# A change to a kernel

A Trainium2 kernel in Tile. Each change is traced through the code before it is run; then its result is given, and at the end why.

## The inputs

From the reference program:

~~~python
D_MODEL = 2048
BATCH = 1
SEQ = 512
DEPTH = 1
CHUNK = 64
GDN_HEAD_DIM = 128
GDN_WIDTH = D_MODEL // 2
GDN_HEADS = GDN_WIDTH // GDN_HEAD_DIM
SC_WIDTH = D_MODEL - GDN_WIDTH
GDN_CONV = 4
SC_CONV = 3
FFN_CONV = 3
N_MEM = 256
XATTN_HEADS = 4
XATTN_HEAD_DIM = D_MODEL // XATTN_HEADS
D_FF = ((8 * D_MODEL // 3 + 255) // 256) * 256
N_MIX_IN = 4 * GDN_WIDTH + 2 * GDN_HEADS + 3 * SC_WIDTH
EPS = 1e-6
kernel_name = 'hybrid_gdn_shortconv_memxattn_convffn'
_drawn_inputs = setup_inputs
def setup_inputs(seed: int = 0) -> dict:
    key = jax.random.key(seed)
    ks = jax.random.split(key, 24)
    L, D = DEPTH, D_MODEL
    out_scale = (3 * DEPTH) ** -0.5
    def normal(k, shape, std):
        return jax.random.normal(k, shape, jnp.float32) * std
    def gain(k, shape):
        return 1.0 + normal(k, shape, 0.02)
    dt = jnp.exp(jax.random.uniform(ks[6], (L, GDN_HEADS), jnp.float32,
                                    math.log(1e-3), math.log(1e-1)))
    return {
        'x': normal(ks[0], (BATCH, SEQ, D), 1.0),
        'mem': normal(ks[1], (BATCH, N_MEM, D), 1.0),
        'mix_norm': gain(ks[2], (L, D)),
        'w_mix_in': normal(ks[3], (L, D, N_MIX_IN), D ** -0.5),
        'gdn_conv': normal(ks[4], (L, GDN_CONV, 3 * GDN_WIDTH), GDN_CONV ** -0.5),
        'gdn_a_log': jnp.log(jax.random.uniform(ks[5], (L, GDN_HEADS), jnp.float32, 1.0, 16.0)),
        'gdn_dt_bias': dt + jnp.log(-jnp.expm1(-dt)),
        'gdn_out_norm': gain(ks[7], (L, GDN_HEAD_DIM)),
        'sc_conv': normal(ks[8], (L, SC_CONV, SC_WIDTH), SC_CONV ** -0.5),
        'w_mix_out': normal(ks[9], (L, D, D), D ** -0.5 * out_scale),
        'xattn_norm': gain(ks[10], (L, D)),
        'mem_norm': gain(ks[11], (L, D)),
        'w_xq': normal(ks[12], (L, D, D), D ** -0.5),
        'w_xk': normal(ks[13], (L, D, D), D ** -0.5),
        'w_xv': normal(ks[14], (L, D, D), D ** -0.5),
        'w_xo': normal(ks[15], (L, D, D), D ** -0.5 * out_scale),
        'ffn_norm': gain(ks[16], (L, D)),
        'w_ffn_up': normal(ks[17], (L, D, 2 * D_FF), D ** -0.5),
        'ffn_conv': normal(ks[18], (L, FFN_CONV, 2 * D_FF), FFN_CONV ** -0.5),
        'w_ffn_down': normal(ks[19], (L, D_FF, D), D_FF ** -0.5 * out_scale),
        'final_norm': gain(ks[20], (D,)),
    }
def setup_inputs(seed=0):
    import zlib
    import numpy as np
    out = dict(_drawn_inputs(seed))
    spreads = {}
    factors = {'mix_norm': 3.627,
     'gdn_out_norm': 24.706,
     'xattn_norm': 8.0,
     'mem_norm': 8.0,
     'ffn_norm': 21.286,
     'final_norm': 8.252}
    for name, (base, spread) in spreads.items():
        noise = np.random.default_rng([zlib.crc32(name.encode()), seed]).standard_normal(out[name].shape)
        drawn = base * np.exp(spread * noise) if base else spread * noise
        out[name] = __import__('jax').numpy.asarray(drawn.astype(out[name].dtype))
    for name, factor in factors.items():
        out[name] = (out[name] * factor).astype(out[name].dtype)
    return out
~~~

## The kernel

This version passes the check below. Parts that the changes do not touch are left out, as marked.

~~~python
from contextlib import ExitStack
import numpy as np
import concourse.bass as bass
import concourse.tile as tile
from concourse import mybir
from concourse._compat import with_exitstack
F32 = mybir.dt.float32
F32R = mybir.dt.float32r
AF = mybir.ActivationFunctionType
ALU = mybir.AluOpType
AX = mybir.AxisListType
P = 128
S = 512
D = 2048
KT = D // P
H = 8
# ... lines 17 to 19 left out
DFF = 5632
NF = DFF // P
# ... lines 22 to 26 left out
B = 32
NB = P // B
G = 2
CB = B // G
# ... lines 31 to 38 left out
M_ID, M_U, M_ADDU, M_STRU, M_BLK = range(5)
NMASK = 5
def masks():
# ... lines 42 to 48 left out
    out[:, M_BLK] = row // B == col // B
    return out
def identities():
    out = np.zeros((P // G, G, CB, B), np.float32)
    for c in range(B):
        out[:, c // CB, c % CB, c] = 1.0
    return out.reshape(P, CB * B)
@with_exitstack
def trunk(ctx: ExitStack, tc: tile.TileContext, g):
    nc = tc.nc
    cpool = ctx.enter_context(tc.tile_pool(name="cpool", bufs=1))
    tp = ctx.enter_context(tc.tile_pool(name="tp", bufs=64))
    wp = ctx.enter_context(tc.tile_pool(name="wp", bufs=3))
    sp = ctx.enter_context(tc.tile_pool(name="sp", bufs=2))
    psm = ctx.enter_context(tc.tile_pool(name="psm", bufs=3, space=bass.MemoryType.PSUM))
    psg = ctx.enter_context(tc.tile_pool(name="psg", bufs=5, space=bass.MemoryType.PSUM))
    dpool = ctx.enter_context(tc.tile_pool(name="dpool", bufs=1, space=bass.MemoryType.DRAM))
# ... lines 66 to 68 left out
    nd_d = [dpool.tile([4, 4, NB, B, B], F32, tag=f"nd_d{i}", name=f"nd_d{i}") for i in range(2)]
    xd_d = [dpool.tile([4, 4, NB, B, B], F32, tag=f"xd_d{i}", name=f"xd_d{i}") for i in range(2)]
# ... lines 71 to 73 left out
    y_d = dpool.tile([H, P, S], F32, tag="y_d", name="y_d")
    x2t_d = dpool.tile([4, P, D], F32, tag="x2t_d", name="x2t_d")
    hf_d = dpool.tile([NF // 2, 7, P, S // 2], F32, tag="hf_d", name="hf_d")
    gc_d = dpool.tile([4, H, P], F32, tag="gc_d", name="gc_d")
    uid = [0]
    def nm(s):
        uid[0] += 1
        return f"{s}_{uid[0]}"
    def T(s, dt=F32):
        return tp.tile([P, S], dt, tag="t", name=nm(s))
    def PM(s="pm"):
        return psm.tile([P, S], F32, tag="pm", name=nm(s))
    def PG(s="pg"):
        return psg.tile([P, S], F32, tag="pg", name=nm(s))
    def v4(ap):
        return ap.rearrange("p (j c) -> p j c", j=4)
# ... lines 90 to 102 left out
    def mrep(i):
        return mk[:, i : i + 1, :].broadcast_to([P, 4, P])
# ... lines 105 to 108 left out
    def wpiece(src):
        st = wp.tile([P, 1024], F32, tag="wst", name=nm("wst"), bufs=WST)
# ... lines 111 to 115 left out
        hi = wp.tile([P, 1024], F32R, tag="whi", name=nm("whi"))
        lo = wp.tile([P, 1024], F32R, tag="wlo", name=nm("wlo"))
        nc.scalar.copy(hi, st)
        nc.vector.tensor_tensor(lo, st, f(hi), op=ALU.subtract)
        return hi, lo
    def split(t, s):
        th, tl = T(s + "h", F32R), T(s + "l", F32R)
        nc.scalar.copy(th, t)
        nc.vector.tensor_tensor(tl, t, f(th), op=ALU.subtract)
        return th, tl
    def mm3(ps, wh, wl, xh, xl, first, last):
        nc.tensor.matmul(ps, wh, xh, start=first, stop=False)
        nc.tensor.matmul(ps, wh, xl, start=False, stop=False)
        nc.tensor.matmul(ps, wl, xh, start=False, stop=last)
    def mm2(ps, wh, wl, x, first, last):
        n = x.shape[1] // 2
        nc.tensor.matmul(ps, wh, x, start=first, stop=False, skip_group_check=True)
        nc.tensor.matmul(ps[:, n:], wl, x[:, :n], start=False, stop=last, skip_group_check=True)
    def mm2s(ps, hi, lo, xs, first, last):
        n = xs[0].shape[1] // 2
        for k, x in enumerate(xs):
            nc.tensor.matmul(ps, hi[:, k * P : (k + 1) * P], x, start=first and k == 0, stop=False, skip_group_check=True)
# ... lines 138 to 152 left out
    def weave(chain, wait):
        chains.append([chain, clock[0] + wait, True])
# ... lines 155 to 167 left out
    def piece():
        while order and len(ahead) < 2:
            ahead.append(wpiece(order.pop(0)))
        return ahead.pop(0)
# ... lines 172 to 177 left out
    def rsqrt_begin(ms, ps, scale, bias):
        n = ms.shape[1]
        y, t = (T(s2)[:, :n] if n >= 256 else sp.tile([P, n], F32, tag=f"rs{n}{s2}", name=nm(s2)) for s2 in ("rsy", "rst"))
        nc.scalar.activation(y, ps, AF.Ln, scale=scale, bias=bias)
        nc.scalar.activation(y, y, AF.Exp, scale=-0.5)
# ... lines 183 to 203 left out
    def add_squares(acc, x, first):
        if first:
# ... lines 206 to 215 left out
    def mem_parts(i):
        for k in range(2):
            mw = T("mw", F32R)
            sl = slice(k * NMEM, (k + 1) * NMEM)
            c = col(C_MEMN + 2 * i + k)
            nc.scalar.activation(mw[:, :NMEM], m2s[i][:, sl], AF.Identity, scale=c)
            nc.vector.scalar_tensor_tensor(mw[:, NMEM:], m2s[i][:, sl], c, f(mw)[:, :NMEM], op0=ALU.mult, op1=ALU.subtract)
            mws.append(mw)
    early, eraw = {}, {}
    def early_load(i, q, c0=0, c1=1024):
        if c0 == 0:
            eraw[q, i] = wp.tile([P, 1024], F32, tag="wst", name=nm("wst"), bufs=WST)
# ... lines 228 to 232 left out
    for _ in range(WARM):
        nc.tensor.matmul(v4(warm), onesr, onesr.unsqueeze(1).broadcast_to([P, 4, P]), start=True, stop=True)
    with tc.manual_schedule(engines={mybir.EngineType.Activation, mybir.EngineType.DVE, mybir.EngineType.SP}):
# ... lines 236 to 253 left out
        nc.scalar.activation(na, col(C_ALOG, 8), AF.Exp)
# ... lines 255 to 258 left out
    def mem_cols():
        psr = PG("psrm")
        for mt in range(2):
            for k in range(2):
                c = slice(k * NMEM + mt * P, k * NMEM + (mt + 1) * P)
# ... lines 264 to 275 left out
    def mem_halves(t):
        th = T("kth", F32R)
        nc.scalar.copy(th[:, :NMEM], t)
        nc.vector.tensor_tensor(th[:, NMEM:], t, f(th)[:, :NMEM], op=ALU.subtract)
# ... lines 280 to 282 left out
    def values(w, then, beside):
        srcs = [w[r, i] for r in range(2, KT) for i in range(2)]
        out, sums, halves_ = [], [], []
        ps = [PG("psk") for _ in range(2)]
        for i in range(2):
            for k in range(8):
                for q in range(2):
                    hi, lo = early[q, 2 * i + k // 4]
                    c = slice(k % 4 * P, (k % 4 + 1) * P)
                    mm2(ps[q], hi[:, c], lo[:, c], mws[8 * i + k], i == 0 and k == 0, i == 1 and k == 7)
        sums += ps
        def finish():
            due = halves_.pop(0) if halves_ else None
            if sums:
                halves_.append(mem_sum(sums.pop(0), False))
            if due is not None:
                out.append(mem_halves(due))
        for j in range(len(srcs)):
# ... lines 301 to 311 left out
            mm2s(ps, *ready.pop(0), mws[8 * i : 8 * i + 8], i == 0, i == 1)
            if i == 1:
                sums.append(ps)
        while sums or halves_:
# ... lines 316 to 329 left out
        nc.vector.tensor_tensor(xacc, xacc, sq, op=ALU.add)
    def mem_squares(i):
        sq = T("sq")
        nc.scalar.activation(sq, m2s[i], AF.Square)
        nc.gpsimd.dma_start(macc, sq, accum_op=ALU.add)
    HK = KT // 2
    S2 = S // 2
    LO, HI = slice(0, S2), slice(S2, S)
    def norm_x(n):
        i = n // 2 + n % 2 * HK
        nc.vector.scalar_tensor_tensor(xts[i], xts[i], col(C_MIXN + i), r0[0], op0=ALU.mult, op1=ALU.mult)
    folds = [(hd, ng, q) for hd in range(XH) for ng in range(4) for q in range(2)]
    fold_w = []
    def fold_pieces(n):
        while len(fold_w) < min(n, len(folds)):
            fold_w.append(wpiece(g["w_xo"][folds[len(fold_w)]]))
    NG = 2 * H
    wba = T("wba").rearrange("p (k n) -> p k n", k=KT)
    nc.vector.memset(wba, 0.0)
    def beside_values(j):
        if j < 6:
            load_x(2 if j else 6)
        elif j == 6:
            nc.sync.dma_start(wba[:, :, 0:NG], g["w_ba"])
        elif j == 20:
            nc.sync.dma_start(mk, g["masks"])
        if 0 < j <= 8:
            squares(2 * j - 2)
# ... lines 358 to 370 stand in the diff
    ident = mk[:, M_ID, :]
    psba = PM("psba")
    def gate_rows(m):
        for n, k in enumerate((2 * m, 2 * m + HK, 2 * m + 1, 2 * m + 1 + HK)):
            nc.tensor.matmul(psba[n * B : (n + 1) * B], wba[:, k], xts[k], start=m == 0, stop=m == 3, skip_group_check=True)
    tt = nc.vector.tensor_tensor
    tbs, uss = [], []
    def open_pool(kept, name, bufs, **more):
        stack = ctx.enter_context(ExitStack())
        kept[:] = [stack, stack.enter_context(tc.tile_pool(name=nm(name), bufs=bufs, **more))]
    def TB(s, dt=F32):
        return tbs[1].tile([P, S], dt, tag="tb", name=nm(s))
    def US(t):
        return uss[1].tile([P, 1024], F32, tag="us", name=nm(t))
    xop = {}
    def operands():
        for r in (1, 2, 3, 4, 5, 6, 7):
            xop[r] = []
    def beside(t):
        o = T("xo", F32R)
        nc.scalar.copy(o[:, LO], t)
        tt(o[:, HI], t, f(o)[:, LO], op=ALU.subtract)
        return o
    def up_prepare(xa, xb):
        xop[1].append(beside(xa[:, LO]))
        xop[2].append(beside(xb[:, LO]))
        xop[3].append(beside(xb[:, HI]))
        tc_, td = TB("tc"), TB("td")
        tt(tc_[:, LO], xa[:, HI], xa[:, LO], op=ALU.subtract)
        tt(tc_[:, HI], xb[:, HI], tc_[:, LO], op=ALU.subtract)
        tt(td[:, LO], xa[:, HI], xb[:, HI], op=ALU.subtract)
        tt(td[:, HI], xb[:, LO], tc_[:, HI], op=ALU.subtract)
        for t, left, right in ((tc_, 5, 6), (td, 7, 4)):
            xop[left].append(beside(t[:, LO]))
            xop[right].append(beside(t[:, HI]))
    def raw(src):
        t = wp.tile([P, 1024], F32, tag="wst", name=nm("wst"), bufs=WST)
        nc.sync.dma_start(t, src)
        return t
    def wsplit(t):
        hi = wp.tile([P, 1024], F32R, tag="whi", name=nm("whi"))
        lo = wp.tile([P, 1024], F32R, tag="wlo", name=nm("wlo"))
        nc.scalar.copy(hi, t)
        tt(lo, t, f(hi), op=ALU.subtract)
        return hi, lo
    def pair_loads(blocks, pos):
        w11, w12, w21, w22 = blocks
        buf = US if pos else lambda t: wp.tile([P, 1024], F32, tag="wst", name=nm(t), bufs=WST)
        s1 = buf("s1")
        if pos == 1:
            nc.gpsimd.dma_start(s1, w21)
        else:
            nc.sync.dma_start(s1, w21)
            nc.gpsimd.dma_start(s1, w22, accum_op=ALU.add)
        a11, a22, a12 = raw(w11), raw(w22), raw(w12)
        if pos == 1:
            return a11, a12, a22, s1, s1
        s3 = buf("s3")
        nc.scalar.activation(s3, a11, AF.Identity, scale=-1.0)
        nc.gpsimd.dma_start(s3, w21, accum_op=ALU.add)
        return a11, a12, a22, s1, s3
    def begin_parts(first):
        a11, a12, a22, s1, s3 = first
        first += [wsplit(a11), wsplit(a12)]
        tt(a11, s1, a11, op=ALU.subtract)
        tt(a12, a12, a11, op=ALU.subtract)
    def begin_products(first):
        px, py = PG("px"), PM("py")
        def some(ps, w, r, low, k0, k1):
            dst, src = (ps[:, HI], LO) if low else (ps, slice(0, S))
            for k in range(k0, k1):
                nc.tensor.matmul(dst, w[low][:, k * P : (k + 1) * P], xop[r][k][:, src], start=low == 0 and k == 0, stop=low == 1 and k == HK - 1, skip_group_check=True)
        bx, by = (px, first[5], 1), (py, first[6], 2)
        for args, low, k0 in ((bx, 0, 0), (bx, 1, 0), (by, 0, 0), (bx, 0, HK - 1), (bx, 1, HK - 1), (by, 1, 0), (by, 0, HK - 1), (by, 1, HK - 1)):
            some(*args, low, k0, HK if k0 else HK - 1)
        first += [px, py]
    def product(ps, w, r, first):
        mm2s(ps, *w, xop[r], first, True)
    def together(t):
        tt(t[:, LO], t[:, LO], t[:, HI], op=ALU.add)
    def quad_left(pos, blocks, first, *between):
        if pos:
            a11, a12, a22, s1, s3 = pair_loads(blocks, pos)
            w1 = wsplit(a11)
            px = PG("px")
            product(px, w1, 1, True)
        else:
            a11, a12, a22, s1, s3, w1, w2, px, py = first
        ga = T("ga")
        nc.scalar.copy(ga, px)
        if pos:
            w2 = wsplit(a12)
            py = PM("py")
            product(py, w2, 2, True)
        between[0]()
        tt(ga, py, ga, op=ALU.add)
        together(ga)
# ... lines 468 to 475 stand in the diff
        else:
            s2 = a11
        product(px, wsplit(s2), 6, False)
        gb = T("gb")
        nc.scalar.copy(gb, px)
        between[2]()
        pz = PG("pz")
        product(pz, wsplit(s1), 5, True)
        ub = T("ub")
# ... lines 485 to 494 stand in the diff
            tt(a12, a12, s2, op=ALU.subtract)
        product(pz, wsplit(a12), 3, False)
        tt(gb, pz, gb, op=ALU.add)
        if whole:
            tt(ga[:, HI], gb[:, LO], gb[:, HI], op=ALU.add)
        else:
            together(gb)
        product(px, wsplit(a22), 4, False)
        ua = T("ua")
        nc.scalar.copy(ua[:, HI], px[:, HI])
        tt(ua[:, LO], px[:, LO], ua[:, HI], op=ALU.add)
        if whole:
            tt(ua[:, HI], ub[:, LO], ub[:, HI], op=ALU.add)
        return ga, gb, ua, ub
    def nothing():
        pass
    quads = []
    for i in range(0, 8, 2):
        quads += [(40 + i, 48 + i, "ch", i), (41 + i, 49 + i, "ch", i + 1), (32 + i, 33 + i, "b", i)]
    for h in range(H):
        quads += [(4 * h, 4 * h + 1, "qk", h), (4 * h + 2, 4 * h + 3, "vz", h)]
    def mix_blocks(pos):
        ta, tb_ = quads[pos][:2]
        return [g["w_mix"][t, q] for t in (ta, tb_) for q in range(2)]
    operands()
    open_pool(tbs, "tb", 8)
    ready_at = (0, 1, 3, 5, 7, 8, 10, 12)
    with tc.manual_schedule(engines={mybir.EngineType.PE}):
        for step in range(4 * XH):
            hd, ng = divmod(step, 4)
            fold_pieces(2 * step + 2)
            if step in (5, 7):
                norm_x(step + 7)
                norm_x(step + 8)
# ... lines 529 to 535 left out
            elif step == 14:
                norm_end(begun, rmem[:, 0])
            if step == 4 * XH - 2:
                fold_pieces(2 * step + 4)
                first = list(pair_loads(mix_blocks(0), 0))
            pss = [PG("psmo") for _ in range(2)]
            for q in range(2):
                hi, lo = fold_w[2 * step + q]
                for mt in range(2):
                    for k in range(2):
# ... lines 546 to 548 left out
                        msl = slice(mt * P, (mt + 1) * P)
                        wsl = slice(k * S, (k + 1) * S)
# ... lines 551 to 553 left out
            if step == 4 * XH - 1:
                begin_parts(first)
            for mt in range(2):
                mt_t = TB("mo")
                nc.scalar.activation(mt_t, pss[mt], AF.Identity, scale=rmc[:, mt : mt + 1])
                nc.scalar.dma_start(mo_d[2 * hd + mt][:, ng * S : (ng + 1) * S], mt_t)
        begin_products(first)
# ... lines 561 to 566 left out
    def gates(ps):
        rows = T("rows")
        nc.scalar.copy(rows, ps)
        yield 0, 1.5
        pst = PG("psbt")
        for j in range(4):
            nc.tensor.transpose(v4(pst)[:, j], v4(rows)[:, j], ident)
        bat = cpool.tile([P, 4, 2 * H], F32, tag="bat", name="bat")
        nc.vector.tensor_reduce(bat, v4(pst).rearrange("p j (q n) -> p j n q", n=B)[:, :, : 2 * H], axis=AX.X, op=ALU.add)
        nc.scalar.activation(beta, bat[:, :, 0:8], AF.Exp, scale=-1.0)
# ... lines 577 to 580 left out
        nc.scalar.activation(tmp1, tmp1, AF.Exp, scale=-1.0)
        nc.scalar.activation(tmp1, tmp1, AF.Ln, bias=1.0)
        nc.vector.scalar_tensor_tensor(gr, gr, 0.0, tmp1, op0=ALU.max, op1=ALU.add)
        nc.vector.scalar_tensor_tensor(gr, gr, -1.0, rep4(na), op0=ALU.mult, op1=ALU.mult)
        yield 0.9, 8.0
# ... lines 586 to 591 left out
        nc.vector.tensor_tensor(kd, gl, gc, op=ALU.subtract)
        nc.scalar.activation(kd, kd, AF.Exp)
        nc.scalar.activation(egl, gl, AF.Exp)
        yield 0.9, 1.5
# ... lines 596 to 600 left out
    def conv(ps, acc, c, taps):
        nc.scalar.activation(acc, ps, AF.Identity, scale=col(c + taps - 1))
        for i in range(1, taps):
            nc.vector.scalar_tensor_tensor(acc[:, i:], ps[:, : S - i], col(c + taps - 1 - i), acc[:, i:], op0=ALU.mult, op1=ALU.add)
    def silu2(src, c):
        acc = T("cv")
        conv(src, acc, c, 4)
        nc.scalar.activation(src, acc, AF.Tanh, scale=0.5)
# ... lines 609 to 613 left out
    def left_tail(kind, i, a, b):
        if kind == "qk":
            keep(0, i, silu2(a, C_GCONV + i * 4))
        elif kind == "vz":
            keep(2, i, silu2(a, C_GCONV + (16 + i) * 4))
        elif kind == "b":
            tt(a, a, sc_y[i], op=ALU.mult)
            nc.scalar.dma_start(ysc_d[i], a)
    def right_tail(kind, i, a, b):
        if kind == "qk":
            keep(1, i, silu2(b, C_GCONV + (8 + i) * 4))
        elif kind == "vz":
            th = T("th")
            nc.scalar.activation(th, b, AF.Tanh, scale=0.5)
            nc.vector.scalar_tensor_tensor(b, th, 1.0, b, op0=ALU.add, op1=ALU.mult)
            keep(3, i, b)
        elif kind == "b":
            tt(b, b, sc_y[i + 1], op=ALU.mult)
            nc.scalar.dma_start(ysc_d[i + 1], b)
        else:
            tt(a, a, b, op=ALU.mult)
            y = sc_y[i] = cpool.tile([P, S], F32, tag="xacc" if i % 2 else "macc", name=nm("ysc"))
            c = C_SCONV + 3 * i
            nc.scalar.activation(y, a, AF.Identity, scale=col(c + 2))
# ... lines 638 to 641 left out
    def run_tails():
        while tails:
            right_tail(*tails.pop())
# ... lines 645 to 653 left out
    def some_parts():
        for i in range(KT // 4):
            mem_parts(i)
    for pos, (_, _, kind, i) in enumerate(quads):
        if pos == 1:
            tbs[0].close()
            open_pool(uss, "us", 4, reuse_waits="tile")
        last = pos == len(quads) - 1
        left = quad_left(pos, mix_blocks(pos) if pos else None, first, nothing, tails_and_mem if last else run_tails, nothing, some_parts if last else nothing)
        ga, _, ua, _ = quad_right(pos, left, True)
        if last:
            for n in range(KT // 4, KT // 2):
                mem_parts(n)
        left_tail(kind, i, ga, ua)
        tails.append((kind, i, ga, ua))
        if pos > 1:
            next(gate_steps, None)
    run_tails()
    uss[0].close()
    dstack = ctx.enter_context(ExitStack())
    dq = dstack.enter_context(tc.tile_pool(name="dq", bufs=8))
    def DQ(s):
        return dq.tile([P, S], F32, tag="dq", name=nm(s))
    def four(ps, lhs, rhs):
        for n in range(4):
            nc.tensor.matmul(v4(ps)[:, n], v4(lhs)[:, n], v4(rhs)[:, n], start=True, stop=True)
    def turn4(ps, t):
# ... lines 681 to 687 stand in the diff
        return d
    def load_decay(hb, j):
        gb = T("gb")
        nc.sync.dma_start(v4(gb), gc_d[j, 4 * hb : 4 * hb + 4, :].unsqueeze(0).broadcast_to([P, 4, P]))
        return gb
    def prepare_chunk(hb, j):
        i = hb, j
        H4 = slice(4 * hb, 4 * hb + 4)
        gb, k, q = load_decay(hb, j), load4("k", 1, hb, j), load4("q", 0, hb, j)
        yield 0, 9.0
        dt = at[i] = DQ("dt")
        for n in range(4):
            nc.vector.scalar_tensor_tensor(v4(dt)[:, n], v4(gb)[:, n], gc[:, j, 4 * hb + n : 4 * hb + n + 1], mk[:, M_ADDU, :], op0=ALU.subtract, op1=ALU.add)
        nc.scalar.activation(dt, dt, AF.Exp)
        pst, psk = PG("pskt"), PG("pskk")
# ... lines 703 to 709 stand in the diff
        nc.vector.tensor_scalar(ss, ss, 4.0 * EPS, None, op0=ALU.add)
        bk[i] = sp.tile([P, 4], F32, tag="bk", name=nm("bk"), bufs=8)
        nc.vector.reciprocal(bk[i], ss)
        nc.vector.tensor_tensor(bk[i], bk[i], beta[:, j, H4], op=ALU.mult)
# ... lines 714 to 722 stand in the diff
        yield 0, 1.5
        psq = PG("pskq")
# ... lines 725 to 740 stand in the diff
            src = nd_d[hb][:, :, :, i * B // 2 : (i + 1) * B // 2, :].rearrange("j n b r c -> (j n b) (r c)")
            nc.sync.dma_start(t, src.unsqueeze(1).broadcast_to([P // G, G, B * B // 2]))
            ab.append(t.rearrange("p (r c) -> p r c", c=B))
        xb = T("xb")
        nc.sync.dma_start(xb, g["idb"])
        x = xb.rearrange("p (c r) -> p c r", c=CB)
        tm = T("tm")
        yield 0, 10.0, 0
        for m in range(B - 1):
            r, n = B - 1 - m, min(m + 1, CB)
            t = tm[:, : r * n].rearrange("p (c i) -> p c i", c=n)
            am = ab[m // (B // 2)][:, m % (B // 2), m + 1 :].unsqueeze(1).broadcast_to([P, n, r])
            nc.vector.tensor_tensor(t, am, x[:, :n, m : m + 1].broadcast_to([P, n, r]), op=ALU.mult)
# ... lines 754 to 760 stand in the diff
        yield 0, 0, 0
    def solve(hb, j):
        i = hb, j
        v = vv[i] = load4("v", 2, hb, j)
        xd = T("xd")[:, : 4 * B].rearrange("p (j r) -> p j r", j=4)
        nc.sync.dma_start(xd, xd_d[hb][j].rearrange("n b c r -> (b c) n r"))
        yield 0, 5.0, 0
        pt[i] = T("pt")
        p_ = v4(pt[i])
        blk = mk[:, M_BLK, :].rearrange("p (b c) -> p b c", c=B).unsqueeze(1).broadcast_to([P, 4, NB, B])
        nc.vector.tensor_tensor(p_.rearrange("p j (b c) -> p j b c", c=B), xd.unsqueeze(2).broadcast_to([P, 4, NB, B]), blk, op=ALU.mult)
        yield 0, 8.0
        psa = PG("psa")
        turn4(psa, pt[i])
        bt = T("bt")
        nc.scalar.copy(bt, psa)
        psv = PG("psvt")
        turn4(psv, v)
        nc.vector.tensor_tensor(v4(v), v4(psv), bc(nk[i], P), op=ALU.mult)
        yield 1.0, 8.0
        gb, k, q = load_decay(hb, j), load4("k", 1, hb, j), load4("q", 0, hb, j)
        for s in (32, 64):
            pairs = [(slice(2 * a * s, (2 * a + 1) * s), slice((2 * a + 1) * s, (2 * a + 2) * s)) for a in range(P // (2 * s))]
            ps1 = PG("ps1")
            ww = T("ww")
            for ev, od in pairs:
                for n in range(4):
                    nc.tensor.matmul(v4(ps1)[od, n, ev], v4(nt[i])[ev, n, od], v4(bt)[ev, n, ev], start=True, stop=True)
            for ev, od in pairs:
                nc.scalar.copy(v4(ww)[od, :, ev], v4(ps1)[od, :, ev])
            yield 0.5, 4.0
            ps2 = PG("ps2")
            for ev, od in pairs:
                for n in range(4):
                    nc.tensor.matmul(v4(ps2)[ev, n, od], v4(ww)[od, n, ev], p_[od, n, od], start=True, stop=True)
            if s == 32:
                ev, od = pairs[0]
                for n in range(4):
                    nc.tensor.matmul(v4(ps2)[od, n, ev], p_[od, n, od], v4(ww)[od, n, ev], start=True, stop=True)
                nc.vector.tensor_tensor(v4(bt)[od, :, ev], v4(bt)[od, :, ev], v4(ps2)[od, :, ev], op=ALU.subtract)
            for ev, od in pairs:
                nc.vector.tensor_tensor(p_[ev, :, od], p_[ev, :, od], v4(ps2)[ev, :, od], op=ALU.subtract)
            yield (0.7, 4.0) if s == 32 else (0.7, 1.0, 0)
        nc.scalar.activation(gb, gb, AF.Exp)
# ... lines 805 to 807 left out
        solved[i] = True
        yield 0, 0, 0
    def recur(hb):
        st = None
        H4 = slice(4 * hb, 4 * hb + 4)
        for j in range(4):
            i = hb, j
            while i not in solved:
                yield 0, 1.0
            r = vv[i]
            if j:
                pr = PG("pr")
                four(pr, ke[i], st)
                nc.vector.tensor_tensor(r, r, pr, op=ALU.subtract)
                yield 0.9, 4.0
            pv = PG("pv")
            four(pv, pt[i], r)
            vn = T("vn")
            nc.vector.tensor_tensor(v4(vn), v4(pv), bc(bk[i], P), op=ALU.mult)
            if 0 < j < 3:
                sn = T("st")
                nc.vector.tensor_tensor(v4(sn), v4(st), bc(egl[:, j, H4], P), op=ALU.mult)
            yield 0.9, 2.5
            pso = PG("pso")
            for n in range(4):
                if j:
                    nc.tensor.matmul(v4(pso)[:, n], v4(st)[:, n], v4(qd[i])[:, n], start=True, stop=False)
                nc.tensor.matmul(v4(pso)[:, n], v4(vn)[:, n], v4(at[i])[:, n], start=j == 0, stop=True)
            if j < 3:
                pss = PG("pss")
                four(pss, kx[i], vn)
                if j:
                    nc.vector.tensor_tensor(sn, sn, pss, op=ALU.add)
                else:
                    sn = T("st")
                    nc.vector.tensor_copy(sn, pss)
                st = sn
            weave(scaled(hb, j, pso), 2.0)
            yield 2.5, 3.0
    def scaled(hb, j, pso):
        q = qq[hb, j]
        s1, o = T("s1"), T("so")
        nc.scalar.activation(s1, pso, AF.Square)
# ... lines 851 to 857 stand in the diff
        psn = PG("psn")
# ... lines 859 to 877 stand in the diff
        return t
    def out_row(n, xs):
        ps = PM("psx1")
        hi, lo = piece()
        for k in range(8):
            mm3(ps, hi[:, k * P : (k + 1) * P], lo[:, k * P : (k + 1) * P], *xs[k], k == 0, k == 7)
            place(0.69)
        return ps
    kts = []
    for n in range(KT):
        ps = PM("psk")
        for i in range(2):
            hi, lo = piece()
            for k in range(8):
                nc.tensor.matmul(ps, hi[:, k * P : (k + 1) * P], mws[8 * i + k], start=i == 0 and k == 0, stop=False, skip_group_check=True)
                place(0.23)
            for k in range(8):
                nc.tensor.matmul(ps[:, NMEM:], lo[:, k * P : (k + 1) * P], mws[8 * i + k][:, :NMEM], start=False, stop=i == 1 and k == 7, skip_group_check=True)
                place(0.12)
        kts.append(mem_out(ps))
    yp, yl = [], []
    for i in range(KT):
        if 8 <= i < 12:
            yl += [loaded(ysc_d[2 * (i - 8) + n]) for n in range(2)]
        if 9 <= i < 13:
            yp += [split(yl[2 * (i - 9) + n], "yp") for n in range(2)]
        for q in range(2):
            hi, lo = piece()
            ps = PM("pswk")
            for hh in range(2):
                dst = ps[:, hh * NMEM : (hh + 1) * NMEM]
                for k in range(4):
                    c = slice(hh * S + k * P, hh * S + (k + 1) * P)
# ... lines 911 to 918 left out
            nc.scalar.activation(wk, ps, AF.Identity, scale=col(C_XN + i))
# ... lines 920 to 930 left out
    yp = [split(loaded(y_d[h]), "yp") for h in range(H)]
# ... lines 932 to 953 left out
    def turn():
        while probs:
            j, gq, pr = probs.pop(0)
            pt4 = PG("ppt")
            for a in range(4):
                nc.tensor.transpose(v4(pt4)[:, a], v4(pr)[:, a], ident)
            for a in range(4):
                dst = slice(j * P, (j + 1) * P)
                nc.scalar.copy(pth[4 * gq + a][:, dst], v4(pt4)[:, a])
                nc.vector.tensor_tensor(ptl[4 * gq + a][:, dst], v4(pt4)[:, a], f(pth[4 * gq + a])[:, dst], op=ALU.subtract)
    for half in range(2):
        for gq in range(2):
            pss = [(PG if gq else PM)("pss") for _ in range(2)]
            for kp in range(KT // 2):
# ... lines 968 to 970 left out
                for tq in range(2):
                    tsl = slice((2 * half + tq) * P, (2 * half + tq + 1) * P)
                    for k in range(2):
                        kk = 2 * kp + k
                        xh, xl = x1p[kk]
                        wsl = slice(k * S, (k + 1) * S)
# ... lines 977 to 981 left out
            for tq in range(2):
                j = 2 * half + tq
                s3 = pss[tq].rearrange("p (h m) -> p h m", h=2)
                mx = sp.tile([P, 2], F32, tag="mx", name=nm("mx"))
                nc.vector.tensor_reduce(mx, s3, axis=AX.X, op=ALU.max)
# ... lines 987 to 989 left out
                sm = sp.tile([P, 2], F32, tag="sm", name=nm("sm"))
                for hh in range(2):
                    nc.scalar.activation(p3[:, hh], s3[:, hh], AF.Exp, bias=mx[:, hh : hh + 1], scale=rs1[:, j : j + 1], accum_out=sm[:, hh : hh + 1])
# ... lines 993 to 1011 left out
    KD = NF // 2
    up_order = [pos // 2 + pos % 2 * KD for pos in range(NF)]
    def up_blocks(pos):
        i = up_order[pos]
        return [g["w_up"][q] for q in ((i, 0), (i, 1), (NF + i, 0), (NF + i, 1))]
    turned = []
    def turn_rest():
        if turned:
            n, x1 = turned.pop()
            psT = PG("psxt")
            for j in range(4):
                nc.tensor.transpose(v4(psT)[:, j], v4(x1)[:, j], ident)
            x2t = cpool.tile([P, S], F32, tag="macc", name=nm("x2t"))
            nc.scalar.copy(x2t, psT)
            nc.scalar.dma_start(x2t_d[:, :, n * P : (n + 1) * P].rearrange("j p c -> p j c"), v4(x2t))
# ... lines 1027 to 1035 left out
    with tc.manual_schedule(engines={mybir.EngineType.PE}):
# ... lines 1037 to 1039 left out
        for idx in range(KT):
# ... lines 1041 to 1044 left out
            if idx == KT - 2:
                first = list(pair_loads(up_blocks(0), 0))
            if idx > 1:
                out_proj(0)
            turn_rest()
            out_proj(1, idx)
            if idx == KT - 1:
                begin_parts(first)
# ... lines 1053 to 1057 left out
            nc.scalar.activation(xs, x1, AF.Identity, scale=col(C_FFNN + n))
# ... lines 1059 to 1061 left out
        begin_products(first)
    A11, NS2, A12 = 2, 3, 5
    phases = ((0, 2), (2, 4), (4, 6), (6, 7))
    slots = [(ph, k, j) for ph in range(3) for k in range(KD) for j in range(2)] + [(3, k, 0) for k in range(KD)]
    store, sums, pieces, fac, fraw, held = {}, {}, {}, {}, {}, {}
# ... lines 1067 to 1082 left out
    def sum_parts(ts):
        hi = wp.tile([P, 1024], F32R, tag="whi", name=nm("whi"))
        lo = wp.tile([P, 1024], F32R, tag="wlo", name=nm("wlo"))
# ... lines 1086 to 1088 left out
        for i, t in enumerate(ts):
            sl = slice(i * n, (i + 1) * n)
            tt(lo[:, sl], t, f(hi)[:, sl], op=ALU.subtract)
        return hi, lo
    def prepare(i):
        if i >= len(slots) or i in sums:
# ... lines 1095 to 1099 left out
        elif ph == 0:
            t = block(0, 1, k)
            store[k] = halves(US("store")) if k >= KD - 4 else [T("store") for _ in range(2)]
            for dst, x, y in zip(store[k], halves(t), halves(held[0])):
                tt(dst, x, y, op=ALU.subtract)
            ts = store[k]
        elif ph == 1 and j == 0:
            held[0] = block(0, 0, k)
            ts = [held[0]]
        elif ph == 1:
            for dst, y in zip(store[k], halves(held[0])):
                tt(dst, dst, y, op=ALU.subtract)
            ts = store[k]
        elif ph == 2 and j == 0:
            ts = [block(1, 0, k)]
        elif ph == 3 and k % 2 == 0:
# ... lines 1116 to 1123 left out
        sums[i] = ts
    def make(i):
        prepare(i)
        prepare(i + 1)
        if i < len(slots) and i not in pieces:
            pieces[i] = sum_parts(sums.pop(i))
    def add_block():
        if adding:
            k = adding.pop(0)
# ... lines 1133 to 1135 left out
    def unit_conv(u, t):
        cv = T("ucv")
        cc = C_FCONV + 3 * t
        nc.scalar.activation(cv, u, AF.Identity, scale=col(cc + 2))
# ... lines 1140 to 1152 left out
    def up_half(pos, uu, gate):
        i, k = up_order[pos], pos // 2
        cv = unit_conv(uu, NF + i)
        if pos % 2 == 0:
            h1[:] = [cpool.tile([P, S], F32, tag="macc", name=nm("h1"))]
# ... lines 1158 to 1160 left out
        tt(gate, gate, cv, op=ALU.mult)
# ... lines 1162 to 1164 left out
    def unit_sums(pos, gate, n):
        k = pos // 2
        a, b = h1[0], gate
        if n == 0:
            s21 = cpool.tile([P, 2, NMEM], F32, tag="rmem", name=nm("s21"))
            s43 = cpool.tile([P, S], F32, tag="xacc", name=nm("s43"))
            sums4[:] = [s21, s43]
            tt(s21[:, 1], a[:, HI], b[:, HI], op=ALU.add)
            tt(s21[:, 0], a[:, LO], s21[:, 1], op=ALU.subtract)
            return
        s21, s43 = sums4
        tt(s43[:, HI], a[:, HI], a[:, LO], op=ALU.subtract)
        tt(s43[:, LO], b[:, LO], s21[:, 0], op=ALU.add)
        nc.scalar.dma_start(hf_d[k, 3:5].rearrange("f p s -> p f s"), s21)
        nc.scalar.dma_start(hf_d[k, 0:2].rearrange("f p s -> p f s"), s43.rearrange("p (f s) -> p f s", f=2))
        nc.scalar.dma_start(hf_d[k, 5:7].rearrange("f p s -> p f s"), b.rearrange("p (f s) -> p f s", f=2))
    held_up = []
    def run_held():
        if held_up:
            pos, ua, ub, gate = held_up.pop()
            if isinstance(gate, tuple):
                gate = gate_half(up_order[pos], normed(*gate, "ug"))
            up_half(pos, normed(ua, ub, "uu"), gate)
    def first_units():
        for k in range(5):
            fac_load(0, k)
    def norm_rest():
        r2[0] = norm_end(r2[0])
    def norm_rows():
        if not r2:
            r2.append(norm_begin([acc2]))
    for i in range(NF):
# ... lines 1197 to 1203 stand in the diff
            held_up.append((i, ua, ub, gate))
            continue
        a12, a22, s2, s3, px, pz, ga, gb, ub = left
        with tc.manual_schedule(engines={mybir.EngineType.Activation, mybir.EngineType.DVE}):
            product(px, wsplit(s3), 7, False)
            tt(a12, a12, s2, op=ALU.subtract)
            product(pz, wsplit(a12), 3, False)
            w4 = wsplit(a22)
            fac_split(0, 0)
            tt(ub, px, ub, op=ALU.add)
            product(px, w4, 4, False)
            make(0)
            tt(gb, pz, gb, op=ALU.add)
            make(1)
            ua = T("ua")
            nc.scalar.copy(ua, px)
            fac_split(0, 1)
    tail = []
    def gate_sum():
        together(gb)
        tail.append(normed(ga, gb, "ug"))
    def up_sum():
        together(ua)
        together(ub)
        tail.append(normed(ua, ub, "uu"))
    def conv_step(c, a=0):
        if not a:
            cv = T("ucv")
            tail.append(cv)
            nc.scalar.activation(cv, tail[-2], AF.Identity, scale=col(c + 2))
# ... lines 1234 to 1238 left out
    last_i = up_order[NF - 1]
    sums2 = []
    later = [gate_sum, lambda: conv_step(C_FCONV + 3 * last_i), lambda: conv_step(C_FCONV + 3 * last_i, 2), gated, up_sum,
             lambda: conv_step(C_FCONV + 3 * (NF + last_i)), lambda: conv_step(C_FCONV + 3 * (NF + last_i), 2),
             lambda: tt(tail[1], tail[1], tail[3], op=ALU.mult)]
    later += [lambda n=n: unit_sums(NF - 1, tail[1], n) for n in range(2)]
# ... lines 1245 to 1250 left out
    def rows(bs, w, xs, off, first, last, only=None):
        hi, lo = w
        xh, xl = xs
        for b in range(4) if only is None else (only,):
            t, ns = b // 2, b % 2
            c = slice(off + t * P, off + (t + 1) * P)
            n = slice(ns * S, (ns + 1) * S)
            mm3_(bs[b], xh[:, c], xl[:, c], hi[:, n], lo[:, n], first, last)
    def mm3_(ps, xh, xl, wh, wl, first, last):
        nc.tensor.matmul(ps, xh, wh, start=first, stop=False)
# ... lines 1261 to 1264 left out
    def square(dst, ss, m):
        nc.scalar.activation(PG("sq"), dst, AF.Square, accum_out=ss[:, m : m + 1])
    def total(ss, n):
        tot, ms, y = (sp.tile([P, n], F32, tag=f"fa{n}{s2}", name=nm(s2)) for s2 in ("tot", "ms2", "fy"))
        nc.vector.tensor_reduce(tot, ss.rearrange("p (j m) -> p j m", j=n), axis=AX.X, op=ALU.add)
        nc.scalar.activation(y, tot, AF.Sqrt, scale=1.0 / D, bias=cst[:, 0:1])
        nc.vector.tensor_scalar(ms, tot, 1.0 / D, EPS, op0=ALU.mult, op1=ALU.add)
        return ms, y
    def refined(ms, y):
        t = sp.tile([P, ms.shape[1]], F32, tag=f"fa{ms.shape[1]}ft", name=nm("ft"))
# ... lines 1275 to 1279 left out
    def factor(ss, n):
        return refined(*total(ss, n))
# ... lines 1282 to 1285 left out
    with tc.manual_schedule(engines={mybir.EngineType.Activation, mybir.EngineType.DVE, mybir.EngineType.Pool, mybir.EngineType.PE}):
        for i, (ph, k, j) in enumerate(slots):
# ... lines 1288 to 1300 left out
            if later and k > 0:
                later.pop(0)()
# ... lines 1303 to 1306 left out
            rows(bs[j], pieces.pop(i), fac[fkey(ph, k)], (k % 2 if ph == 3 else 1 - j if ph == 2 else j) * S2, k == 0, k == KD - 1)
# ... lines 1308 to 1313 left out
            elif ph == 0:
# ... lines 1315 to 1319 left out
            elif ph == 1 and j == 0:
# ... lines 1321 to 1323 left out
            elif ph == 1:
# ... lines 1325 to 1332 left out
            elif ph == 2 and j == 0:
                for q in range(4):
                    tt(c11[q], c11[q], bs[0][q], op=ALU.add)
            elif ph == 2:
                ss01 = sp.tile([P, 8], F32, tag="ss01", name="ss01")
                ss23 = sp.tile([P, 8], F32, tag="ss23", name="ss23")
# ... lines 1339 to 1362 left out
        def last_scaled(q, r, queue):
            o = T("o")
            nc.scalar.activation(o, u2[q], AF.Identity, scale=r)
# ... lines 1366 to 1385 left out
def kernel(**inputs):
# ... lines 1387 to 1399 left out
    w_mix = tiles(np.concatenate(order, axis=1))
# ... lines 1401 to 1404 left out
    cols = np.concatenate(
        [vec(a["mix_norm"][0]), vec(a["xattn_norm"][0]), vec(a["mem_norm"][0]), vec(a["ffn_norm"][0]), vec(a["final_norm"]),
         taps(a["gdn_conv"][0]), taps(a["sc_conv"][0]), taps(a["ffn_conv"][0]), vec(a["gdn_out_norm"][0]),
         np.broadcast_to(a["gdn_a_log"][0], (P, H)), np.broadcast_to(a["gdn_dt_bias"][0], (P, H))], axis=1)
    arrays = {
# ... lines 1410 to 1422 left out
        "w_dn": np.ascontiguousarray(a["w_ffn_down"][0].reshape(NF, P, 2, 1024).transpose(0, 2, 1, 3)),
# ... lines 1424 to 1433 left out
~~~

## The check

Each version is built for the chip and then run in the instruction-level simulator with its race detector on. The run must end, and the outputs must be finite and agree with the reference within bounds. A version can fail by a data race, a semaphore race, a deadlock, NaN or inf, wrong values, a read of memory that it has not written, or a refusal by the build. The simulator fills memory that was never written with NaN and refuses most reads of bytes that still belong to an earlier tile. Tile gives a tile its slot at its first write; tiles of one tag take their slots in the order in which the code first writes them, while other ready work may be reordered; a deadlock over slots is found when the kernel is built.

## Change 1, to the kernel above

~~~diff
--- before.py
+++ after.py
@@ -358,13 +358,13 @@
             squares(2 * j - 1)
         elif 8 < j < 16:
             mem_squares(j - 8)
-        if j == 10:
+        if j == 12:
             r0.append(norm_begin([xacc]))
-        elif j == 12:
+        elif j == 14:
             r0[0] = norm_end(r0[0])
-        elif j > 12 and j < 25:
-            norm_x(j - 13)
-        elif j == 25:
+        elif 14 < j < 27:
+            norm_x(j - 15)
+        elif j == 27:
             mem_cols()
     with tc.manual_schedule(engines={mybir.EngineType.PE, mybir.EngineType.SP, mybir.EngineType.Activation, mybir.EngineType.DVE}):
         vts = values(g["w_xv"], fold_pieces, beside_values)
@@ -468,8 +468,9 @@
         between[1]()
         if pos == 1:
             s1 = US("s1")
-            tt(s1, s3, a22, op=ALU.add)
-            tt(s3, s3, a11, op=ALU.subtract)
+            if True:
+                tt(s1, s3, a22, op=ALU.add)
+                tt(s3, s3, a11, op=ALU.subtract)
         if pos:
             s2 = US("s2")
             tt(s2, s1, a11, op=ALU.subtract)
@@ -485,10 +486,11 @@
         nc.scalar.copy(ub, pz)
         between[3]()
         return a12, a22, s2, s3, px, pz, ga, gb, ub
+    behind = []
     def quad_right(pos, left, whole):
         a12, a22, s2, s3, px, pz, ga, gb, ub = left
         product(px, wsplit(s3), 7, False)
-        tt(ub, px, ub, op=ALU.add)
+        behind[:] = [tt(ub, px, ub, op=ALU.add)]
         if not whole:
             together(ub)
         if pos:
@@ -681,7 +683,7 @@
         for n in range(4):
             nc.tensor.transpose(v4(ps)[:, n], v4(t)[:, n], ident)
     kx, nt, at, bk, nk, pt, vv, ke, qd, qq = ({} for _ in range(10))
-    prepared, solved = [0, 0], {}
+    prepared, solved, sums = [0, 0], {}, {}
     def load4(s2, t, hb, j):
         d = T(s2)
         nc.sync.dma_start(v4(d), qkvz_d[t, 4 * hb : 4 * hb + 4, :, j * P : (j + 1) * P].rearrange("h p c -> p h c"))
@@ -703,7 +705,9 @@
         turn4(pst, k)
         four(psk, k, k)
         yield 1.4, 2.5, 0
-        ss = sp.tile([P, 4], F32, tag="ss", name=nm("ss"), bufs=3)
+        if j == 0:
+            sums[hb] = sp.tile([P, 16], F32, tag="ss", name=nm("ss"))
+        ss = sums[hb][:, 4 * j : 4 * j + 4]
         junk = T("junk")
         for n in range(4):
             nc.scalar.activation(v4(junk)[:, n], v4(pst)[:, n], AF.Square, accum_out=ss[:, n : n + 1])
@@ -714,9 +718,6 @@
         kx[i] = T("kx")
         nc.vector.tensor_tensor(v4(kx[i]), v4(pst), bc(kd[:, j, H4], P), op=ALU.mult)
         yield 0, 1.5, 0
-        nk[i] = sp.tile([P, 4], F32, tag="nk", name=nm("nk"), bufs=8)
-        nc.scalar.activation(nk[i], ss, AF.Ln, scale=0.25)
-        nc.scalar.activation(nk[i], nk[i], AF.Exp, scale=0.5)
         nt[i] = T("nt")
         for n in range(4):
             nc.vector.scalar_tensor_tensor(v4(nt[i])[:, n], v4(psk)[:, n], bk[i][:, n : n + 1], v4(dt)[:, n], op0=ALU.mult, op1=ALU.mult)
@@ -725,16 +726,19 @@
         four(psq, k, q)
         yield 0.9, 1.5, 0
         nc.vector.tensor_tensor(dt, psq, dt, op=ALU.mult)
-        nd = T("nd")
-        nc.vector.tensor_tensor(v4(nd), v4(nt[i]), mrep(M_BLK), op=ALU.mult)
-        ndc = T("ndc")[:, : 4 * B].rearrange("p (j c) -> p j c", j=4)
-        nc.vector.tensor_reduce(ndc, v4(nd).rearrange("p j (b c) -> p j c b", c=B), axis=AX.X, op=ALU.add)
-        nc.sync.dma_start(nd_d[hb][j].rearrange("n b r c -> (b r) n c"), ndc)
+        for b in range(NB):
+            d = slice(b * B, (b + 1) * B)
+            nc.gpsimd.dma_start(nd_d[hb][j][:, b].rearrange("n r c -> r n c"), v4(nt[i])[d, :, d])
         prepared[hb] += 1
         yield 0, 0, 0
     def invert(hb):
         while prepared[hb] < 4:
             yield 0, 1.0, 0
+        n16 = sp.tile([P, 16], F32, tag="nk", name=nm("nk"))
+        nc.scalar.activation(n16, sums[hb], AF.Ln, scale=0.25)
+        nc.scalar.activation(n16, n16, AF.Exp, scale=0.5)
+        for j in range(4):
+            nk[hb, j] = n16[:, 4 * j : 4 * j + 4]
         ab = []
         for i in range(2):
             t = T("ab")
@@ -754,7 +758,7 @@
             nc.vector.tensor_tensor(x[:, :n, m + 1 :], x[:, :n, m + 1 :], t, op=ALU.subtract)
             if m % 2:
                 yield 0, 2.75, 0
-        nc.sync.dma_start(xd_d[hb].rearrange("j n b (g c) r -> (j n b g) c r", g=G), x)
+        nc.gpsimd.dma_start(xd_d[hb].rearrange("j n b (g c) r -> (j n b g) c r", g=G), x)
         for j in range(4):
             weave(solve(hb, j), 4.0 + 8.0 * j)
         weave(recur(hb), 30.0)
@@ -851,7 +855,6 @@
         nc.scalar.activation(o, pso, AF.Identity, scale=hgain)
         nc.scalar.activation(q, q, AF.Square, scale=0.128)
         nc.gpsimd.tensor_tensor(s1, s1, q, op=ALU.add)
-        z = load4("z", 3, hb, j)
         yield 0, 4.0, 0
         sh, sl = split(s1, "sn")
         yield 0, 6.0
@@ -859,19 +862,27 @@
         nc.tensor.matmul(psn, onesr, sh, start=True, stop=False)
         nc.tensor.matmul(psn, onesr, sl, start=False, stop=True)
         nc.scalar.activation(s1, psn, AF.Ln, bias=cst[:, 1:2], scale=1.0 / P)
-        nc.scalar.activation(s1, s1, AF.Exp, scale=-0.5)
-        yield 0.5, 2.5, 0
-        nc.vector.tensor_tensor(o, o, s1, op=ALU.mult)
-        nc.gpsimd.tensor_tensor(o, o, z, op=ALU.mult)
-        nc.sync.dma_start(y_d[4 * hb : 4 * hb + 4, :, j * P : (j + 1) * P].rearrange("h p c -> p h c"), v4(o))
+        kept.setdefault(hb, []).append((s1, o))
+        yield 0.5, 1.0, 0
+        if j < 3:
+            return
+        for n in range(4):
+            s1, o = kept[hb][n]
+            z = load4("z", 3, hb, n)
+            nc.scalar.activation(s1, s1, AF.Exp, scale=-0.5)
+            nc.vector.tensor_tensor(o, o, s1, op=ALU.mult)
+            yield 0, 1.2, 0
+            nc.gpsimd.tensor_tensor(o, o, z, op=ALU.mult)
+            nc.gpsimd.dma_start(y_d[4 * hb : 4 * hb + 4, :, n * P : (n + 1) * P].rearrange("h p c -> p h c"), v4(o))
         yield 0, 0
+    kept = {}
     order += [g["w_xk"][n, i] for n in range(KT) for i in range(2)]
     order += [g["w_xq"][i, q] for i in range(KT) for q in range(2)]
     order += [g["w_mo"][n, 1] for n in range(KT)]
     for hb in range(2):
         for j in range(4):
-            weave(prepare_chunk(hb, j), 4.0 + 10.0 * j + hb * 72.0)
-        weave(invert(hb), 20.0 + hb * 77.0)
+            weave(prepare_chunk(hb, j), 4.0 + 10.0 * j + hb * 75.0)
+        weave(invert(hb), 20.0 + hb * 80.0)
     def loaded(src):
         t = T("yg")
         nc.sync.dma_start(t, src)
@@ -1197,7 +1208,7 @@
         if i == 1:
             tbs[0].close()
             open_pool(uss, "us", 4, reuse_waits="tile")
-        left = quad_left(i, up_blocks(i) if i else None, first, norm_rest if i == 1 else turn_rest, run_held, first_units if i == NF - 1 else nothing, norm_rows)
+        left = quad_left(i, up_blocks(i) if i else None, first, norm_rest if i == 1 else turn_rest, nothing if i == 1 else run_held, first_units if i == NF - 1 else nothing, run_held if i == 1 else norm_rows)
         if i < NF - 1:
             ga, gb, ua, ub = quad_right(i, left, False)
             gate = gate_half(up_order[i], normed(ga, gb, "ug")) if i else (ga, gb)
~~~

### Trace

**Step 1. The hunks, in order.**
- `beside_values`: norm_begin, norm_end, norm_x and mem_cols fire two trips later.
- `quad_left`: an `if True:` around two `tt` calls. `quad_right`: the result of `tt` is kept in `behind`.
- `sums` becomes a dict. `ss` becomes 4-column slices of a [P,16] tile (tag "ss", bufs 2 instead of 3).
- `nk` moves to `invert` as one [P,16] tile (tag "nk", 2 instead of 8).
- The `nd`/`ndc` tiles (tag "t") go. Four gpsimd DMAs per chunk copy diagonal blocks of `nt` to `nd_d`.
- The store to `xd_d` moves to the gpsimd queue.
- `scaled` keeps `(s1, o)` per chunk and finishes all four at j == 3. The y_d store moves to gpsimd.
- The hb offsets go from 72 to 75 and from 77 to 80.
- FFN loop at i == 1: `run_held` moves from `between[1]` to `between[3]`.

**Step 2. Does every trip of `beside_values` still happen?** `srcs` has 14*2 = 28 entries, so j runs 0..27. norm_x gets j-15 for 15..26, which is 0..11. Steps 5 and 7 of the fold give 12, 13 and 14, 15. mem_cols fires at j = 27, the last trip, and the mem_squares DMAs (j 9..15) are written before it. norm_begin at 12 follows squares, which end at j = 8. All sixteen rows are covered, on trips of the same parity as before.

**Step 3. `if True:` and `behind`.** Neither alters an instruction. `behind[:] = [...]` stores a Python value that no printed line reads.

**Step 4. Is `sums[hb]` set before j = 1..3 read it?** Chunk 0 of a half is woven at 4.0 and chunk 1 at 14.0, and both pass the same yields, so chunk 0 gets there 10 earlier. The picker of chains is left out. `values` has its own local `sums = []`. The later `store, sums, pieces... = {}` rebinds this name, but it stands after the attention phase, when the GDN chains are finished. Two halves and two bufs mean no slot of "ss" is reused. Each `accum_out` column is written before `tensor_scalar` reads it.

**Step 5. Is `nk` written before its readers?** `invert` waits for `prepared[hb] < 4` to be false. Each chunk has then added 4*EPS to its slice, the same value that the old activation read. `solve`, the printed reader (`bc(nk[i], P)`), is woven only at the end of `invert`. `bc` already takes slices such as `egl[:, j, H4]`.

**Step 6. Do the block DMAs write what the reduce wrote?** The old path kept, for partition b*32+r, the 32 columns of block b: ndc[(b r), n, c]. The new source `v4(nt[i])[d, :, d]` has shape [32, 4, 32] on partitions 32b.., and the destination `nd_d[hb][j][:, b]` as "r n c" matches. The partition is dim 0 alone, and the last dim is a contiguous 128-byte run. Four values of b cover [4, NB, B, B]. The load in `invert` reads the DRAM tile behind a tracked dependency. No cast or transpose is asked of the queue, and the Trainium skill allows plain DMAs from GpSimd.

**Step 7. `xd_d` and `y_d` through gpsimd.** These are fp32 to fp32, and the readers are `solve` and `loaded(y_d[h])`. The queue alone does not order these stores before the loads that read them, but Tile supplies the semaphores from the DRAM tile's accesses. The lines that drain the chains before `loaded(y_d[h])` are left out.

**Step 8. Does `kept[hb]` hold four entries at j = 3?** `recur` weaves `scaled` once per chunk, in order, with equal waits, and the chunks are several microseconds apart. Entry n is therefore chunk n. `z` is loaded for n and multiplied on GpSimd in SBUF, which is legal. `open_pool`'s parameter `kept` is local. Up to six more "t" tiles stay live in this phase, minus the removed `nd` and `ndc`. That total involves `mem_out`, `wk` and other omitted lines, so it cannot be formed.

**Step 9. Is the order of `run_held` at i == 1 still sound logically?** `norm_rows` ran at i = 0 in `between[3]`, so `r2` is filled. `norm_rest` at i = 1 in `between[0]` finishes it before `run_held`. Dropping `norm_rows` at i = 1 changes nothing, since it acts only `if not r2`. `held_up` is popped before the append of i = 1. The values are right. The slots are a separate question.

**Step 10. How many "t" slots are live at `between[3]` of i = 1?** The pool has `bufs=64`.
- `up_prepare` runs for 8 pairs and fills seven lists with `T("xo")`: 7*8 = 56. All are needed until unit 43.
- `r2[0]`: `rsqrt_begin` takes its y from `T(...)` for n >= 256, here 512. No output is passed to `norm_end`, unlike `norm_end(begun, rmem[:, 0])`. So one slot: 57.
- Held from i = 0: `(ga, gb)` as a tuple plus `ua, ub`, 4 slots: 61.
- From i = 1: `ga = T("ga")`, `gb = T("gb")`, `ub = T("ub")`, all first written before `between[3]()`: 64.

Before the change, at `between[1]`, only `ga` of i = 1 existed, which gives 62.

**Step 11. What does `run_held` ask for then?** Its first act is `normed(*gate, "ug")`, and the name argument points to a new tile of the kind `T(s)`. The body of `normed` is left out. Read that way, the old code's "ug" takes the 63rd slot and the new code asks for a 65th slot.

**Step 12. Could anything free a slot first?** The held `ga, gb` are released only by the reads that write "ug". The held `ua, ub` go in the "uu" call after it. The i = 1 `ga, gb, ub` are released by its own `normed` calls, whose tiles are first written later under the same tag. The `xo` tiles wait for products of later units, whose copies also need "t" tiles. `r2[0]` is needed by `normed` itself. Reordering cannot help, because first writes of one tag keep code order. The cycle closes on itself and would be found at build.

**Step 13. Steady state.** For i >= 2 the held set is gate, ua, ub (3), and `run_held` is back at `between[1]`: 57 + 3 + 1 = 61, plus one is 62. Only i == 1 overflows.

**Step 14. Weighing.** The DRAM rewrites, `ss`/`nk` and `kept` all close on printed lines apart from the space of step 8. The fault met first would be the slot cycle at i == 1, certain on every schedule if `normed` takes a "t" tile and `r2[0]` lives in one. Both are strongly suggested by printed calls but not shown. The forecast is a deadlock over slots of tag "t", with real doubt from the hidden body.

Verdict before the run: it deadlocks (chance of passing: 42 in 100).

### Result

The version deadlocked.

~~~text
DeadlockException: Deadlock detected!
Tile ug_2585_14119 (needed by I-14120, InstTensorTensor from kernel.py::1157) is waiting for a slot of tag 't' of pool 'tp' (bufs=64); all of that tag's slots are held by ga_2543_13876, ga_2572_14041, gb_2548_13908, gb_2580_14094, rsy_2555_13937, ua_2563_14005, ub_2552_13931, ub_2584_14117, xo_2338_12953, xo_2339_12956, xo_2340_12959, xo_2343_12968, xo_2344_12971, xo_2345_12974, xo_2346_12977, xo_2365_13074, xo_2366_13077, xo_2367_13080, xo_2370_13089, xo_2371_13092, xo_2372_13095, xo_2373_13098, xo_2392_13195, xo_2393_13198, xo_2394_13201, xo_2397_13210, xo_2398_13213, xo_2399_13216, xo_2400_ [cut]
Tile whi_2627_14380 (needed by I-14382, InstTensorCopy from kernel.py::413) is waiting for a slot of tag 'whi' of pool 'wp' (bufs=3); all of that tag's slots are held by whi_2616_14290, whi_2623_14335, whi_2625_14358.
Tile wst_2666_14607 (needed by I-14608, InstDMACopy from kernel.py::408) is waiting for a slot of tag 'wst' of pool 'wp' (bufs=5); all of that tag's slots are held by wst_2601_14218, wst_2633_14414, wst_2634_14416, wst_2635_14418, wst_2665_14605.
Tile s3_2668_14611 (needed by I-14612, InstActivation from kernel.py::429) is waiting for a slot of tag 'us' of pool 'us_2564' (bufs=4); all of that tag's slots are held by s1_2632_14411, s1_2664_14602, s2_2647_14479, s3_2636_14420.
If the tiles on a line above must be live at the same time, raise bufs= for their tag or give some of them another tag.
  line 1440, in kernel: with tile.TileContext(nc) as tc:
~~~

## Trying a fix

Steps 10 to 12 found it. The first line names `ug_2585_14119` waiting on tag 't' (`bufs=64`); before the cut it lists the predicted holders: both units' `ga`, `gb` and `ub`, `ua_2563_14005`, `rsy_2555_13937` and `xo` tiles. `run_held` must run before `ub` takes the last slot.

~~~diff
--- before.py
+++ after.py
@@ -1209,5 +1209,5 @@
             tbs[0].close()
             open_pool(uss, "us", 4, reuse_waits="tile")
-        left = quad_left(i, up_blocks(i) if i else None, first, norm_rest if i == 1 else turn_rest, nothing if i == 1 else run_held, first_units if i == NF - 1 else nothing, run_held if i == 1 else norm_rows)
+        left = quad_left(i, up_blocks(i) if i else None, first, norm_rest if i == 1 else turn_rest, nothing if i == 1 else run_held, run_held if i == 1 else first_units if i == NF - 1 else nothing, norm_rows)
         if i < NF - 1:
             ga, gb, ua, ub = quad_right(i, left, False)
~~~

At `between[2]` only `ga` and `gb` of unit 1 exist, so 56 + 1 + 4 + 2 = 63 slots are held and `ug` takes the 64th. Its reads then free the held pair before the later tiles. The call still comes later than before the change. The margin is zero at `ug`, and temporaries in the left-out `gate_half` could matter. A race or wrong value elsewhere could have been hidden by the build failure, but the traced rewrites look sound. Chance of passing: 82 in 100.

The patched version passed the check.

The run confirms that a slot remains for `ug` in `between[2]` and that the temporaries of the left-out `gate_half` fit; the patched version was not run on a chip. The patch cures the fault for the check, but `run_held` stands one callback earlier than the change put it. `between[1]` would be another place. "`run_held` must run before `ub`" is too strict: the message also offers more `bufs` or another tag.

## Why change 1 failed

A callback that takes slots before it frees any needs a slot that is free where it is called, or one that other work can free without it. The rule comes from the message and from Tile's order: first writes of one tag keep code order, and a slot comes back only after the last use of its tile. Before the change, the call in `between[1]` came ahead of the first writes of unit 1's `gb` and `ub`, which left two slots free. The waits on `whi`, `wst` and `us` likely follow from this one.

On a chip. The build stops while the instructions are being ordered, so no program exists and nothing reaches a chip.

The trace in hindsight. The forecast was right: steps 10 to 12 decided it, and their count holds. Step 11 rested on the left-out body of `normed`, and step 10 on that of `norm_end` for the slot of `r2[0]`; the message settles both. The space doubt of step 8 is not what stopped this build, since the message names no tile kept by `scaled`. The pass of the patched version, which keeps those hunks, shows that the space suffices there.

To carry over. When a callback that both takes and frees slots of a nearly full tag is moved past other first writes of that tag, count the live tiles at the new call point and add the callback's own first tile before anything it frees.
